# A change to a kernel

A Trainium2 kernel in raw Bass. Each change is traced through the code before it is run; then its result is given, and at the end why.

## The inputs

From the reference program:

~~~python
D_MODEL = 1024
BATCH = 1
SEQ = 256
DEPTH = 2
D_SSM = D_MODEL // 2
SSM_GROUP = 16
SSM_GROUPS = D_SSM // SSM_GROUP
SSM_STATE = 64
DT_MIN = 1e-3
DT_MAX = 1e-1
D_ATTN = D_MODEL - D_SSM
HEAD_DIM = 64
N_HEADS = D_ATTN // HEAD_DIM
MOBA_BLOCK = 256
MOBA_TOPK = 3
Q_CHUNK = 32
REL_BUCKETS = 32
REL_MAX_DIST = 128
CONV_WIDTH = 31
D_CONV = D_MODEL
FFN_HIDDEN = 2816
FFN_CONV_WIDTH = 3
N_EVEN = (DEPTH + 1) // 2
N_ODD = DEPTH // 2
EPS = 1e-6
_first_inputs = first_inputs
_narrow_inputs = first_inputs
GRID_W = 64
CTX_LEN = 256
N_MIXERS = 2
N_MLA = (DEPTH + 1) // 2
N_HYENA = DEPTH // 2
MLA_HEADS = 16
QK_NOPE = 64
QK_ROPE = 32
QK_DIM = QK_NOPE + QK_ROPE
V_HEAD = 64
Q_LORA = 512
KV_LORA = 256
ROPE_THETA = 10000.0
Q_BLOCK = 128
HY_BANDS = 16
HY_POS_DIM = 1 + 2 * HY_BANDS
HY_FILTER_HIDDEN = 64
HY_DECAY_SLOW = math.log(100.0) / 1.5
HY_DECAY_FAST = math.log(100.0) / 0.3
HY_FILTER_INIT = 0.02
D_FF = 2816
F32 = jnp.float32
_drawn_inputs = setup_inputs
def setup_inputs(seed=0):
    out = dict(first_inputs(seed))
    for name, value in second_inputs(seed + 1).items():
        if name != "x":
            out[name + "_2"] = value
    return out
def setup_inputs(seed=0):
    import zlib
    import numpy as np
    out = dict(_drawn_inputs(seed))
    spreads = {}
    factors = {'ctx_2': 8.0,
     'c_ctx_2': 8.0,
     'mod_b_2': 8.0,
     'norm_mix_g_2': 8.0,
     'norm_ffn_g_2': 22.964,
     'mla_w_dq_2': 8.0,
     'mla_g_q_2': 8.0,
     'mla_w_uq_2': 8.0,
     'mla_w_dkv_2': 6.514,
     'mla_g_kv_2': 8.0,
     'mla_w_uk_2': 8.0,
     'mla_w_uv_2': 6.418,
     'mla_w_o_2': 6.906,
     'hy_b_in_2': 8.0,
     'hy_conv_b_2': 8.0,
     'hy_f_b1_2': 4.041,
     'hy_f_freq1_2': 8.0,
     'hy_f_b2_2': 3.249,
     'hy_f_freq2_2': 8.0,
     'hy_decay_2': 4.539,
     'hy_b_out_2': 64.0,
     'ffn_conv_b_2': 61.019}
    for name, (base, spread) in spreads.items():
        noise = np.random.default_rng([zlib.crc32(name.encode()), seed]).standard_normal(out[name].shape)
        drawn = base * np.exp(spread * noise) if base else spread * noise
        out[name] = jnp.asarray(drawn.astype(out[name].dtype))
    for name, factor in factors.items():
        out[name] = (out[name] * factor).astype(out[name].dtype)
    return out
~~~

## The kernel

This version passes the check below. Parts that the changes do not touch are left out, as marked.

~~~python
import math
from contextlib import ExitStack
import numpy as np
import concourse.bass as bass
from concourse import mybir
F32 = mybir.dt.float32
F32R = mybir.dt.float32r
BF16 = mybir.dt.bfloat16
ALU = mybir.AluOpType
ACT = mybir.ActivationFunctionType
AX_X = mybir.AxisListType.X
P = 128
T = 256
D = 1024
DT = D // P
# ... lines 16 to 24 left out
TAPS = 31
PE_TAPS = 8
# ... lines 27 to 31 left out
MASKED = -1.0e30
# ... lines 33 to 39 left out
COL, _n = {}, 0
for _name, _rows in PAR:
    COL[_name] = _n
    _n += _rows
PAR_ROWS = _n
MOD_COLS = 384
MOD_BLOCKS = 6 * D // MOD_COLS
MOD_SLOTS = 6
PM_COLS = D
PM_FIRST = 16
PM_PIECES = 48
PM_SLOTS, PM_LATE = 8, 6
AB = (0, 1, 2, 4, 6, 3, 5, 7)
LATER_SLOTS = 6
def consts():
# ... lines 55 to 58 left out
    row, col = np.repeat(np.arange(T // 64, dtype=np.float32), 64), np.tile(np.arange(64, dtype=np.float32), T // 64)
# ... lines 60 to 100 left out
def weight_chunks(w):
    up_2 = w["ffn_w_up_2"]
    ffn = [dict(gate=w["ffn_w_gate"][i], up=w["ffn_w_up"][i], down=w["ffn_w_down"][i]) for i in range(2)]
# ... lines 104 to 132 left out
def laid_out(w):
# ... lines 134 to 146 left out
    bias = np.where(dist[:, :, None] >= 0, w["rel_bias"][bucket], np.float32(MASKED))
# ... lines 148 to 160 left out
        self.sem, self.n = sem, 0
# ... lines 162 to 165 left out
def build(nc, A, out):
    with ExitStack() as ctx:
# ... lines 168 to 170 left out
        def sem(name):
            if name not in names:
                names[name] = ctx.enter_context(nc.semaphore(name))
            return names[name]
# ... lines 175 to 182 left out
        par = sb("par", [P, PAR_ROWS])
# ... lines 184 to 188 left out
        ones = sb("ones", [P, P])
# ... lines 190 to 193 left out
        def at(off, *shape):
            n = int(np.prod(shape))
            assert off + n <= ARENA, (off, shape)
            v = arena[:, off:off + n]
            if len(shape) == 2:
                v = v.rearrange("p (a b) -> p a b", a=shape[0])
            if len(shape) == 3:
                v = v.rearrange("p (a b c) -> p a b c", a=shape[0], b=shape[1])
            return v
        HALF = DT // 2 * MOD_COLS
        START_SLOTS = 3
        mod_acc = [at(START_SLOTS * HALF + i * 2 * MOD_COLS, 2, MOD_COLS) for i in range(3)]
        ffn0 = START_SLOTS * HALF + 3 * 2 * MOD_COLS
        gate_c, up_c, gate_s, act_f = (at(ffn0 + 512 * i, 2, T) for i in range(4))
        FREE = ffn0 + 4 * 512
        mod_w = [at((0 if i < START_SLOTS else FREE - START_SLOTS * HALF) + i * HALF, DT // 2, MOD_COLS) for i in range(MOD_SLOTS)]
# ... lines 210 to 226 left out
        pm_w = [at(a, PM_COLS) for a in (0, 1024, 2048, 3072, E_TABLE + 1024, E_TABLE + ST * T + 1024)]
        pm_w += [raw[2][:, i * PM_COLS:(i + 1) * PM_COLS] for i in range(2)]
        pm_late = [raw[i // 2][:, i % 2 * PM_COLS:(i % 2 + 1) * PM_COLS] for i in range(PM_LATE)]
        c_raw = hf[:, 0:4, :].rearrange("p (e a) (b c) -> p e (a b) c", e=2, c=32)
        c_tmp = [hf[:, 4 + 2 * i:6 + 2 * i, :].rearrange("p a (b c) -> p (a b) c", c=32) for i in range(2)]
        padded = at(FREE, DT, T + TAPS - 1)
# ... lines 233 to 242 stand in the diff
        q_raw, k_pe, q_p = at(256, 4, T), at(2560, 2, T), at(3072, 4, T)
        rope_cos, rope_sin, turn_w = at(1280, T), at(1536, T), at(1792, P)
        c_q = at(6144, QL // P, T)
        c_kv = at(7168, KVL // P, 2, T)
        ctx_t = at(FREE + 2048, DT, T)
# ... lines 248 to 276 left out
        bank = [ctx.enter_context(nc.psum_tensor(f"bank{i}", [P, 512], F32)) for i in range(8)]
# ... lines 278 to 286 left out
        LAST_FFN = 3
        MB = {1: 0, 4: MOD_BLOCKS}
# ... lines 289 to 292 left out
        mod_landed = [sem(f"mod_landed{i}") for i in range(MOD_SLOTS)]
# ... lines 294 to 312 left out
        E_POOL = ST // 4
        def e_pair(v, link, g):
# ... lines 315 to 317 left out
            part = e_part[g >= E_POOL]
# ... lines 319 to 338 left out
        def column(name, k=0):
# ... lines 340 to 343 left out
        NORMS = [norm_of(x, column("norm_g", 0), 0, 0), norm_of(x, column("norm_g", 1), 0, 24),
# ... lines 345 to 347 left out
                 norm_of(c_q, column("mla_g_q_2"), kt=QL // P, width=QL, parts=q_parts)]
        for e in range(2):
            NORMS.append(norm_of(c_kv[:, :, e, :], column("mla_g_kv_2"), kt=KVL // P, width=KVL,
                                 parts=tuple(kv_part(v)[:, :, e, :] for v in (a_hi, a_lo))))
        NORMS += [norm_of(x, column("norm_ffn_g_2", 0), 3, 24), norm_of(x, column("norm_mix_g_2", 1), 4, 0),
                  norm_of(x, column("norm_ffn_g_2", 1), 4, 24), norm_of(x, column("final_g_2"), parts=None)]
# ... lines 354 to 367 left out
        def _(sp):
            def load(q, i=None):
                s = q % SLOTS
                more = 0 if i is None else 6 * i
                if q >= SLOTS:
                    sp.wait_ge(hi_done, q - SLOTS + 1 + more)
                    sp.wait_ge(lo_done, q - SLOTS + 1 + more)
                src = A["stream"][bass.ds(q + more, 1)].rearrange("o p n -> (o p) n")
                sp.dma_start(raw[s][:], src).then_inc(raw_landed[s], 16)
            def load_mod(m, i=None):
                more = 0 if i is None else 6 * i
                buf, landed, _, n = MOD_HALF[m]
                sp.wait_ge(sem("mod_used"), MOD_SLOTS + m - n + 1 + more)
                src = A["mod_stream"][bass.ds(m + more, 1)].rearrange("o p (k n) -> (o p) k n", k=DT // 2)
# ... lines 382 to 388 stand in the diff
                for c in range(c0, dict(stream)[name] if c1 is None else c1):
                    load(Q[name] + c)
            def load_ffn(f, b0):
                q = Q[f"ffn{f}"]
                load(q)
                load(q + 1)
                with sp.Fori(0, 5) as i:
                    for e in range(2):
                        for j in range(3):
                            load(q + 2 + 3 * e + j, i)
                            if b0 is not None:
                                if e == j == 0:
                                    sp.wait_ge(sem("h_ready"), H[FFN_NORM[f] + 1])
                                load_mod(2 * b0 + 3 * e + j, i)
                load(q + 32)
                if b0 is not None:
                    for kh in range(2):
                        load_mod(2 * b0 + 30 + kh)
            def load_pm(m):
                buf, landed, _ = PM_PIECE[m]
                first = 0 if m < PM_FIRST else PM_FIRST
                n = PM_LATE if first else PM_SLOTS
                if m >= first + n:
                    sp.wait_ge(sem("pm_used"), m - n + 1)
                sp.dma_start(buf, A["mod_pe"][m]).then_inc(landed, 16)
            def load_bias(h):
                if h >= 4:
                    sp.wait_ge(sem("scores_used"), h - 3)
                sp.dma_start(sq[:, 2 * (h % 4):2 * (h % 4) + 2, :], A["bias"][h].rearrange("p (t k) -> p t k", t=2))\
                    .then_inc(sem(f"bias_landed{h % 4}"), 16)
            for m in range(PM_FIRST):
                load_pm(m)
                if m == 11:
                    load_plain("ab_in", 0, 1)
            load_plain("ab_in", 1, 2)
            sp.wait_ge(sem("pm_used"), PM_FIRST)
            load_plain("ab_in", 2, 6)
            sp.wait_ge(sem("h_ready"), H[1])
            for h in range(4):
                load_bias(h)
            load_plain("ab_in", 6)
            load_plain("glu")
            load_plain("ab_out", 0, 2)
            sp.wait_ge(hi_done, Q["ab_out"] + 2)
            sp.wait_ge(lo_done, Q["ab_out"] + 2)
# ... lines 434 to 437 left out
                    load_bias(h + 3)
            sp.wait_ge(sem("pm_used"), PM_PIECES)
            for c in range(2, 4):
                load(Q["ab_out"] + c)
            load_ffn(0, MB[1])
            load_later(0, 6)
            load_plain("cm_in", 0, 6)
            load_later(6, 12)
            load_plain("cm_in", 6, 7)
            load_later(12, 18)
            load_plain("cm_in", 7)
            load_later(18, 20)
            load_plain("cm_out", 0, 1)
            load_later(20, 27)
            load_plain("cm_out", 1, 3)
            load_later(27, 48)
            load_plain("cm_out", 3)
            load_ffn(1, MB[4])
            for name in ("dq", "dkv"):
                load_plain(name)
                if name == "dq":
                    sp.wait_ge(sem("mod_used"), MOD_SLOTS + 4 * MOD_BLOCKS)
                    sp.dma_start(ctx_t, A["ctx_t"].rearrange("p (k t) -> p k t", k=DT)).then_inc(sem("ctx_landed"), 16)
                    for n, dst in (("rope_cos", rope_cos), ("rope_sin", rope_sin), ("turn", turn_w)):
                        sp.dma_start(dst, A[n]).then_inc(sem("rope_landed"), 16)
            for name in ("uq", "ukv", "mla_out"):
                load_plain(name)
            sp.wait_ge(sem("mla_scores"), 2 * MH)
            sp.dma_start(pos, A["hy_z"]).then_inc(sem("hy_net_landed"), 16)
            sp.dma_start(hy_w[0], A["hy_f_w1_2"][0]).then_inc(sem("hy_net_landed"), 16)
            sp.dma_start(hy_w[1], A["hy_f_w2_2"][0]).then_inc(sem("hy_net_landed"), 16)
            for i, n in enumerate(("hy_f_b1_2", "hy_f_freq1_2", "hy_f_b2_2", "hy_f_freq2_2")):
                sp.dma_start(hy_cols[0:HY_HID, i:i + 1], A[n].rearrange("a k -> k a")).then_inc(sem("hy_net_landed"), 16)
            load_ffn(2, None)
            for n, dst in (("dft", dft), ("idft", idft)):
                sp.dma_start(dst, A[n].rearrange("p (a b t) -> p a b t", a=2, b=2)).then_inc(sem("hy_landed"), 16)
            sp.dma_start(hy_cols[:, 4:6], A["hy_negt"]).then_inc(sem("hy_landed"), 16)
            sp.dma_start(decay, A["hy_decay_2"][0].partition_broadcast(P)).then_inc(sem("hy_landed"), 16)
            load_plain("hy_in", 0, 3)
            sp.wait_ge(sem("norm_sum"), 13)
            sp.dma_start(sq[0:HY_HID].rearrange("p a b -> p (a b)"), A["hy_f_w3_2"][0]).then_inc(sem("hy_w3_landed"), 16)
            load_plain("hy_in", 3, 12)
            load_plain("hy_out")
            load_ffn(3, None)
            for p in range(4):
                sp.wait_ge(sem("x_ready"), 20 + p + 1)
                sp.dma_start(out[:, 2 * p:2 * p + 2, :], tiles_of(x, p)).then_inc(sem("stored"), 16)
            sp.wait_ge(sem("stored"), 64)
# ... lines 486 to 503 left out
        def _(act):
            nxt = [0]
            def hi(q, i=None):
                s = q % SLOTS
                act.wait_ge(raw_landed[s], LANDED[q] + (0 if i is None else 32 * i))
                if q >= SLOTS:
                    act.wait_ge(chunk_done, q - SLOTS + 1 + (0 if i is None else 6 * i))
# ... lines 511 to 523 left out
            def norm_upper(n):
                v = NORMS[n]
                for p in range(v["kt"] // 2):
                    act.wait_ge(sem("scaled"), SCALED[n] + p + 1)
                    for k in range(2 * p, 2 * p + 2):
                        if v["l"] is None:
                            ins = nc.scalar.activation(v["parts"][0][:, k, :], hf[:, k, :], ACT.Copy)
                        else:
                            ins = nc.scalar.activation(v["parts"][0][:, k, :], hf[:, k, :], ACT.Identity,
                                                       bias=mod[:, v["l"], v["sh"] + k:v["sh"] + k + 1])
# ... lines 534 to 551 left out
            act.dma_start(par[:], A["par"]).then_inc(sem("par_landed"), 16)
# ... lines 553 to 557 left out
            nc.scalar.activation(silu_c[:], par[:, COL["c"]:COL["c"] + 24], ACT.Silu).then_inc(sem("silu_c_ready"), 1)
            act.wait_ge(sem("const_ready"), 1)
            nc.scalar.activation(silu_wide[:, :, 0], par[:, COL["c"]:COL["c"] + DT], ACT.Silu).then_inc(sem("wide_ready"), 1)
            nc.scalar.activation(cols_[:, 0, :], par[:, COL["log_dt"]:COL["log_dt"] + ST], ACT.Exp).then_inc(sem("dt_ready"), 1)
# ... lines 562 to 579 left out
            for c in range(8):
# ... lines 581 to 583 left out
                what, part = AB[c] // 2, AB[c] % 2
# ... lines 585 to 633 left out
            for n in range(UT):
                c0 = COL["ssm_glu_b"] + n
# ... lines 636 to 650 left out
            def ffn(f):
                last, two = f == LAST_FFN, f >= 2
# ... lines 653 to 655 left out
                def step(s, q, i=None):
# ... lines 657 to 659 left out
                    for e in range(2):
                        ins = nc.scalar.activation(gate_c[:, e, :], half(4, e), ACT.Identity,
                                                   scale=par[:, bass.ds(wb[center] + 2 * s + e, 1)],
                                                   bias=par[:, bass.ds(bb + 2 * s + e, 1)])
                    ins.then_inc(sem("tap_ready"), 1)
                    yield
                    if two:
# ... lines 667 to 669 left out
                        for e in range(2):
                            ins = nc.scalar.activation(up_c[:, e, :], half(5, e), ACT.Identity,
                                                       scale=par[:, bass.ds(wu[center] + 2 * s + e, 1)],
                                                       bias=par[:, bass.ds(bu_ + 2 * s + e, 1)])
# ... lines 674 to 710 left out
            def later_copy(g):
# ... lines 712 to 714 left out
                nc.scalar.activation(later_acc[g % 2], half(3, 0), ACT.Copy).then_inc(sem("later_copied"), 1)
            norm_x(2, 0)
            for p in range(4):
# ... lines 718 to 722 left out
                for e in range(2):
                    c0 = COL["cm_b_in"] + DT + 2 * p + e
# ... lines 725 to 727 left out
                for e in range(2):
                    for t in range(PE_TAPS):
                        n, c0 = e * PE_TAPS + t, COL["cm_dw_w"] + DT * (TAPS - PE_TAPS + t) + 2 * p + e
                        if p:
                            act.wait_ge(sem("diag_used"), 2 * PE_TAPS * (p - 1) + n + 1)
                        nc.scalar.activation(diag[n], ident[:], ACT.Copy, scale=par[:, c0:c0 + 1]).then_inc(sem("diag_ready"), 1)
# ... lines 734 to 862 left out
            for j, c in enumerate(HY):
# ... lines 864 to 867 left out
                for e in range(2):
                    c0 = COL["hy_b_in_2"] + 2 * c + e
# ... lines 870 to 879 left out
                if j in HY_FILTER:
                    n = HY_FILTER.index(j)
                    act.wait_ge(sem("filter_done"), n + 1)
                    for part, dst in enumerate((f_re, f_im)):
                        for ft in range(2):
                            ins = nc.scalar.activation(dst[:, ft, 512 * n:512 * n + 512], bank[2 * part + ft][:], ACT.Copy)
# ... lines 886 to 895 left out
            ffn(3)
            norm_x(FINAL_2, 16)
        @block.vector
        def _(dve):
# ... lines 900 to 903 left out
            def lo(q, i=None):
                s = q % SLOTS
                dve.wait_ge(hi_done, q + 1 + (0 if i is None else 6 * i))
# ... lines 907 to 910 left out
                    nxt[0] += 1
            nc.vector.memset(ones[:], 1.0)
# ... lines 913 to 924 stand in the diff
                    buf, landed, n, _ = MOD_HALF[2 * b + kh]
                    w = buf[:, kt % 4, :]
                    c = silu_c[:, c0 + kt:c0 + kt + 1]
# ... lines 928 to 948 stand in the diff
            dt, dec, mag, th, k_, r_ = (cols_[:, i, :] for i in range(6))
            sn, cs = cols_[:, 8, :], cols_[:, 9, :]
            abr, abi, den, n0, n1, cr, ci = (cols_[:, i, :] for i in (10, 11, 18, 19, 20, 21, 22))
            lr, li = (par[:, COL[n]:COL[n] + ST] for n in ("ssm_a_re", "ssm_a_im"))
# ... lines 953 to 956 left out
            def reduce_angle(dst, src, tmp):
# ... lines 958 to 962 left out
                link(nc.vector.tensor_scalar(tmp, src, float(1 / two_pi), magic, ALU.mult, ALU.add))
                link(nc.vector.tensor_scalar(tmp, tmp, magic, None, ALU.subtract))
                link(nc.vector.scalar_tensor_tensor(dst, tmp, -hi_, src, ALU.mult, ALU.add))
                link(nc.vector.scalar_tensor_tensor(dst, tmp, -mid, dst, ALU.mult, ALU.add))
                link(nc.vector.scalar_tensor_tensor(dst, tmp, -low, dst, ALU.mult, ALU.add))
# ... lines 968 to 970 left out
            link(nc.vector.tensor_scalar(r_, cols_[:, 6, :], float(np.pi / 2), None, ALU.add))
# ... lines 972 to 978 left out
            link(nc.vector.tensor_tensor(den, n0, n1, ALU.add))
            link(nc.vector.reciprocal(den, den))
            link(nc.vector.tensor_scalar(abr, abr, -1.0, None, ALU.add))
# ... lines 982 to 1001 left out
            for k in range(7):
# ... lines 1003 to 1005 left out
                chain_wait(square)
# ... lines 1007 to 1011 left out
            for k in range(4):
                m = 1 << k
                for e, p in ((e2, pows[k]), (e1, pows[4 + k])):
# ... lines 1015 to 1019 left out
                    ins = nc.vector.tensor_tensor(up[:, 1], pow_a[:, 1, :, 0:m], pow_b[:, 0, :, 0:m], ALU.add)
                    if k < 3 or e is e2:
# ... lines 1022 to 1030 stand in the diff
                c0, c1 = 8 * g0, 8 * g1
                bias = par[:, COL["mod_b"] + c0:COL["mod_b"] + c1]
                src = half(6, 0) if g0 == 0 else half(4, 1)
                link(nc.vector.tensor_tensor(mod[:, 0, c0:c1], src[:, c0:c1], bias, ALU.add))
# ... lines 1035 to 1038 left out
            def norm(n):
# ... lines 1040 to 1043 left out
                if v["l"] is not None:
                    sc = v["sh"] + 8
                    link(nc.vector.scalar_tensor_tensor(gains[:, n % 2, :], mod[:, v["l"], sc:sc + 8], 1.0, v["g"](0, DT), ALU.add, ALU.mult))
# ... lines 1047 to 1053 left out
                def lower(p):
                    dve.wait_ge(sem("upper_ready"), SCALED[n] + p + 1)
                    for k in range(2 * p, 2 * p + 2):
                        up, low = v["parts"][0][:, k, :].bitcast(F32), v["parts"][1][:, k, :]
                        if v["l"] is None:
                            ins = nc.vector.tensor_tensor(low, hf[:, k, :], up, ALU.subtract)
                        else:
                            ins = nc.vector.scalar_tensor_tensor(low, hf[:, k, :], mod[:, v["l"], v["sh"] + k:v["sh"] + k + 1], up,
                                                                 ALU.add, ALU.subtract)
# ... lines 1063 to 1101 left out
            def turned_back(j):
# ... lines 1103 to 1105 left out
                nc.vector.tensor_tensor(c_[:, 1, :], c_[:, 1, :], s_[:, 0, :], ALU.add).then_inc(sem("state_ready"), 1)
            def y_out(n):
                c0 = COL["ssm_d"] + n
                dve.wait_ge(sem("ssm_y_done"), 4 * n + 4)
                nc.vector.scalar_tensor_tensor(u_t[:, n, :], u_t[:, n, :], par[:, c0:c0 + 1], half(Y_BANK[n], 0),
                                               ALU.mult, ALU.add).then_inc(sem("y_ready"), 1)
            def head(h):
# ... lines 1113 to 1118 left out
                nc.vector.scalar_tensor_tensor(s, bank[3][:].rearrange("p (a b) -> p a b", a=2), HD ** -0.5,
                                               sq[:, 2 * (h % 4):2 * (h % 4) + 2, :], ALU.mult, ALU.add).then_inc(sem("scores_used"), 1)
# ... lines 1121 to 1186 left out
            def ffn(f, l, b0, c0):
                last, two = f == LAST_FFN, f >= 2
                q0, wb, wu, _, _ = ffn_columns(f)
                done = f * (FT // 2)
                def taps(dst, b, w, s):
                    n = [None, None]
                    shifts = ((0, 1), (2, -1)) if two else ((1, 1), (0, 2))
                    for k, (tap, d) in enumerate(shifts):
                        for e in range(2):
                            if k:
                                chain_wait(n[e])
                            o, src = (dst[:, e, d:], half(b, e)[:, 0:T - d]) if d > 0 else (dst[:, e, 0:T - 1], half(b, e)[:, 1:T])
                            ins = nc.vector.scalar_tensor_tensor(o, src, par[:, bass.ds(w[tap] + 2 * s + e, 1)], o, ALU.mult, ALU.add)
# ... lines 1200 to 1202 left out
                def step(s, q, i=None):
                    more_q = 0 if i is None else 6 * i
# ... lines 1205 to 1225 left out
                def run(s, q, nq, i, blocks):
                    g = step(s, q, i)
                    for k in range(3):
                        next(g)
# ... lines 1230 to 1236 stand in the diff
                next(g)
                lo(q0 + 4)
                next(g)
                if f == 2:
                    filter_angle(1)
                turns = 4 if last else 5
                start = chain.n
                per_turn = (8 if two else 4) + (3 * 7 if b0 is not None else 0)
# ... lines 1245 to 1250 left out
                more[0] = 0
                if last:
                    run(9, q0 + 26, q0 + 29, None, {})
# ... lines 1254 to 1260 stand in the diff
                    else:
                        dve.wait_ge(chunk_done, q0 + 33)
                    ins = nc.vector.scalar_tensor_tensor(x[:, k, :], half(k // 2, k % 2), mod[:, l, 40 + k:41 + k], x[:, k, :],
# ... lines 1264 to 1271 stand in the diff
                ins = nc.vector.tensor_copy(both_wide[:, :, i], silu_c[:, 8 + 8 * i:16 + 8 * i])
            ins.then_inc(sem("both_ready"), 1)
            ffn(0, 0, MB[1], 0)
            def layer(l):
                return [mod[:, l, 8 * i:8 * i + 8] for i in range(6)]
            def columns(name, k=0):
                return par[:, COL[name] + 8 * k:COL[name] + 8 * k + 8]
            def bias_to_x(name, l):
                link(nc.vector.tensor_tensor(g1b[:], mod[:, l, 16:24], columns(name), ALU.mult))
                for k in range(DT):
                    ins = nc.vector.tensor_scalar(x[:, k, :], x[:, k, :], g1b[:, k:k + 1], None, ALU.add)
                link(ins)
            def final_norm(n):
                norm_rstd(n)
                for k in range(DT):
# ... lines 1287 to 1292 stand in the diff
            def add_taps(p):
                dve.wait_ge(sem("diag_used"), 2 * PE_TAPS * (p + 1))
                h_ = hf[:, 2 * p:2 * p + 2, :]
                nc.vector.tensor_tensor(h_, h_, bank[p % 3][:].rearrange("p (a b) -> p a b", a=2), ALU.add).then_inc(sem("conv_out"), 1)
            for p in range(4):
                q, fill = Q["cm_in"] + 2 * p, FILL["cm_in"] + 2 * p
                lo_upto(q + 3)
                dve.wait_ge(sem("sig_ready"), p + 1)
                for e in range(2):
                    k = 2 * p + e
                    c0 = COL["cm_b_in"] + k
                    ins = nc.vector.scalar_tensor_tensor(padded[:, k, TAPS - 1:], half(4 + fill % 2, e), par[:, c0:c0 + 1], sig[:, e, :],
                                                         ALU.add, ALU.mult)
# ... lines 1306 to 1310 left out
                for e in range(2):
                    k = 2 * p + e
                    chain.on(nc.vector.tensor_scalar(hf[:, k, :], padded[:, k, 0:T], par[:, wt + k:wt + k + 1], par[:, bt + k:bt + k + 1],
                                                     ALU.mult, ALU.add))
                per = (TAPS - PE_TAPS - 1) // 2
                with dve.Fori(0, 2) as i:
                    more[0] = 2 * per * i
                    for t in range(per):
                        for e in range(2):
                            k = 2 * p + e
                            chain_wait(start + 2 * t + e + 1)
                            tap = per * i + t + 1
                            chain.on(nc.vector.scalar_tensor_tensor(hf[:, k, :], padded[:, k, bass.ds(tap, T)],
                                                                    par[:, bass.ds(wt + k + DT * tap, 1)], hf[:, k, :], ALU.mult, ALU.add))
                more[0] = 0
                chain.n = start + 2 * (TAPS - PE_TAPS)
# ... lines 1327 to 1332 stand in the diff
            for p in range(4):
                h_ = tiles_of(hf, p)
# ... lines 1335 to 1345 left out
            bias = par[:, COL["mod_b_2"]:COL["mod_b_2"] + 48]
            nc.vector.tensor_tensor(mod[:, 3, :], bank[3][:, T:T + 48], bias, ALU.add)
            link(nc.vector.tensor_tensor(mod[:, 2, 0:16], bank[3][:, T + 64:T + 80], bias[:, 0:16], ALU.add))
            add_to_x("cm_out", 1, 16)
            norm(4)
            lo_upto(Q["cm_out"] + 6)
# ... lines 1352 to 1357 stand in the diff
            for c in range(2):
                lo_upto(Q["dq"] + c + 3)
# ... lines 1360 to 1366 left out
            nc.vector.tensor_tensor(k_pe[:, 1, :], k_pe[:, 1, :], q_p[:, 0, :], ALU.add).then_inc(sem("k_pe_ready"), 1)
# ... lines 1368 to 1379 left out
            nc.vector.tensor_tensor(q_p, q_p, q_raw, ALU.add).then_inc(sem("q_pe_ready"), 1)
# ... lines 1381 to 1408 left out
            def product(n):
                dve.wait_ge(sem("spectrum"), n + 1)
                dve.wait_ge(sem("filter_ready"), 2)
                part = slice(512 * n, 512 * n + 512)
                for ft in range(2):
# ... lines 1414 to 1420 left out
                    chain_wait(real)
                    link(nc.vector.tensor_tensor(y_re[:, ft, part], p0, p1, ALU.subtract))
                    chain_wait(imag)
# ... lines 1424 to 1428 left out
            for j, c in enumerate(HY):
# ... lines 1430 to 1436 left out
                for tap, d in ((1, 0), (0, 1), (2, -1)):
                    for e in range(2):
# ... lines 1439 to 1442 left out
                        else:
                            chain_wait(n[e])
# ... lines 1445 to 1453 left out
                if j in HY_TAPS:
# ... lines 1455 to 1457 left out
                    for b in range(2):
                        part = slice(512 * b, 512 * b + 512)
# ... lines 1460 to 1469 left out
            for c in range(4):
                fill = FILL["hy_y"] + c
                dve.wait_ge(sem("hy_y_done"), c + 1)
                for e in range(2):
                    k = 2 * c + e
                    c0 = COL["hy_d_bias_2"] + k
                    ins = nc.vector.scalar_tensor_tensor(z_c[:, DT + k, :], z_c[:, 2 * DT + k, :], par[:, c0:c0 + 1],
                                                         half(4 + fill % 2, e), ALU.mult, ALU.add)
# ... lines 1478 to 1488 left out
            ffn(3, 4, None, None)
            final_norm(FINAL_2)
        @block.tensor
        def _(pe):
            def turn(out_, in_, n=P):
                return nc.tensor.transpose(out_, in_, ident[0:n, 0:n])
            def norm_pair(n, p):
                pairs = NORMS[n]["kt"] // 2
                pe.wait_ge(sem("sq_ready"), SQ[n] + p + 1)
                for k in range(2 * p, 2 * p + 2):
                    ins = nc.tensor.matmul(bank[7][:, 0:T], ones[:], sq[:, k, :], start=(k == 0), stop=(k == 2 * pairs - 1))
                if p == pairs - 1:
                    ins.then_inc(sem("norm_sum"), 1)
# ... lines 1502 to 1515 stand in the diff
                if kt == 0 and g > 2:
                    pm_turn(g - 1)
# ... lines 1518 to 1544 left out
            def three(out_, w_parts, h_parts, first, last, swap=False, **kw):
                pairs = ((0, 0), (0, 1), (1, 0))
                for n, (a, b) in enumerate(pairs):
                    l, r = (h_parts[b], w_parts[a]) if swap else (w_parts[a], h_parts[b])
                    ins = nc.tensor.matmul(out_, l, r, start=first and n == 0, stop=last and n == 2, **kw)
                return ins
            def chunk_ready(q, i=None):
                pe.wait_ge(lo_done, q + 1 + (0 if i is None else 6 * i))
# ... lines 1553 to 1663 left out
            def filter_layer(n):
                if n:
                    pe.wait_ge(sem("hy_hid"), 1)
# ... lines 1667 to 1673 stand in the diff
                    nc.tensor.matmul(bank[b][:], zeros[:, 0:P], zeros[:], start=True, stop=False, skip_group_check=True)
                def up_gate(s, q, i=None, staged=None):
                    more = 0 if i is None else 6 * i
                    for j in range(2):
# ... lines 1678 to 1682 left out
                        for n in range(2):
                            for k in range(DT):
                                if staged is not None and j + n == 0 and k % 2 == 0:
# ... lines 1686 to 1688 left out
                def down(s, q, i=None, last=False):
                    chunk_ready(q, i)
                    pe.wait_ge(sem("act_lo"), done + s + 1)
                    k0 = 0 if last else 2 * (((q - q0 - 4) // 3) % 2)
                    order = [(k, n) for k in range(2) for n in range(DT)]
                    if last:
                        order = [(k, n) for n in range(DT) for k in range(2)]
                    for k, n in order:
                        ins = three(half(n // 2, n % 2), w_at(q, k, 2, n * P), (a_hi[:, k0 + k, :], a_lo[:, k0 + k, :]),
                                    False, last and k == 1, skip_group_check=True)
                        if last and k == 1 and n % 2 and n < DT - 1:
# ... lines 1700 to 1702 left out
                if f == 2:
                    filter_layer(1)
                with pe.Fori(0, 5) as i:
# ... lines 1706 to 1719 stand in the diff
                    for ft in range(2):
                        for t in range(2):
                            ins = nc.tensor.matmul(bank[2 * part + ft][:], dft[:, part, t, ft * P:(ft + 1) * P],
# ... lines 1723 to 1728 stand in the diff
                    pe.wait_ge(sem("conv_out"), 1)
                for e in range(2):
                    for t in range(PE_TAPS):
# ... lines 1732 to 1735 left out
            def later_turn(g):
                pe.wait_ge(sem("later_copied"), g + 1)
                for i in range(2 if g < 2 else 1):
                    for n in range(2):
                        c = T + 64 * i + 8 * g + n
                        ins = nc.tensor.matmul(bank[3][:, c:c + 7:2], later_acc[g % 2][:, n * P:(n + 1) * P], ident[:, i:P:32],
                                               start=True, stop=True)
                ins.then_inc(sem("later_turned"), 1)
            def later(p):
                for m in later_pieces(p):
# ... lines 1746 to 1748 left out
                    pe.wait_ge(sem(f"later_landed{m % LATER_SLOTS}"), 16 * (m // LATER_SLOTS + 1))
                    for i in range(4):
                        ins = nc.tensor.matmul(half(3, 0)[32 * i:32 * i + 32, :], both_wide[:, kt, :], later_w[m % LATER_SLOTS][:, T * i:T * i + T],
# ... lines 1752 to 1755 left out
            for p in range(4):
                for c in range(2 * p, 2 * p + 2):
                    feature_chunk(Q["cm_in"] + c, FILL["cm_in"] + c, DT, h_hi, h_lo, staged=None if c else h_of(2))
# ... lines 1759 to 1764 stand in the diff
                pe.wait_ge(sem("conv_out"), k // 2 + 1)
                ins = nc.tensor.matmul(bank[6][:, 0:T], ones[:], hf[:, k, :], start=(k == 0), stop=(k == DT - 1))
            ins.then_inc(sem("mean_sum"), 1)
            later(5)
# ... lines 1769 to 1777 stand in the diff
                    norm_sum(7)
            pe.wait_ge(sem("h_ready"), H[8])
            for c in range(2):
# ... lines 1781 to 1852 left out
                if h:
                    mla_values(h - 1)
# ... lines 1855 to 1861 stand in the diff
                if j in HY_TAPS:
                    t = HY_TAPS.index(j)
# ... lines 1864 to 1895 left out
            for c in range(4):
# ... lines 1897 to 1899 left out
                for e in range(2):
                    k = 2 * c + e
                    for part, y in enumerate((y_re, y_im)):
                        for ft in range(2):
                            ins = nc.tensor.matmul(half(4 + fill % 2, e), y[:, ft, k * P:(k + 1) * P], idft[:, part, ft, :],
# ... lines 1905 to 1911 stand in the diff
    from concourse.bass_utils import run_bass_kernel_spmd
    nc = bacc.Bacc("TRN2", target_bir_lowering=False, num_devices=1, dynamic_dma_scratch_size=1024)
# ... lines 1914 to 1923 left out
~~~

## The check

Each version is built for the chip and then run in the instruction-level simulator with its race detector on. The run must end, and the outputs must be finite and agree with the reference within bounds. A version can fail by a data race, a semaphore race, a deadlock, NaN or inf, wrong values, a read of memory that it has not written, or a refusal by the build. The simulator fills memory that was never written with NaN and refuses most reads of bytes that still belong to an earlier tile.

## Change 1, to the kernel above

~~~diff
--- before.py
+++ after.py
@@ -233,10 +233,11 @@
         sig = at(FREE + DT * (T + TAPS - 1), 2, T)
         mean = at(FREE + DT * (T + TAPS - 1) + 512, T)
         diag = [at(ffn0 + i * P, P) for i in range(2 * PE_TAPS)]
-        LATER = FREE + START_SLOTS * HALF
-        later_w = [at(LATER + i * PM_COLS, PM_COLS) for i in range(LATER_SLOTS)]
-        later_acc = [at(LATER + LATER_SLOTS * PM_COLS + i * T, T) for i in range(2)]
-        both_wide = at(LATER + LATER_SLOTS * PM_COLS + 2 * T, DT, 32)
+        later_w = [at(i * PM_COLS, PM_COLS) for i in range(LATER_SLOTS)]
+        later_acc = [at(LATER_SLOTS * PM_COLS + i * T, T) for i in range(2)]
+        MOD_KEEP = FREE + START_SLOTS * HALF
+        mod_keep = at(MOD_KEEP, MOD_BLOCKS * MOD_COLS)
+        both_wide = at(MOD_KEEP + MOD_BLOCKS * MOD_COLS, DT, 32)
         v_mla = at(0, 2 * KEYS // T, D)
         Q_HEADS = 8704
         q_head, k_head = at(Q_HEADS, MH, T), at(Q_HEADS + MH * T, MH, KEYS)
@@ -382,7 +383,9 @@
                 sp.dma_start(buf, src).then_inc(landed, 16)
             def load_later(m0, m1):
                 for m in range(m0, m1):
-                    if m >= LATER_SLOTS:
+                    if m < LATER_SLOTS:
+                        sp.wait_ge(sem("mod_used"), MOD_SLOTS + 2 * MOD_BLOCKS)
+                    else:
                         sp.wait_ge(sem("later_used"), m - LATER_SLOTS + 1)
                     sp.dma_start(later_w[m % LATER_SLOTS], A["mod_later"][m]).then_inc(sem(f"later_landed{m % LATER_SLOTS}"), 16)
             def load_plain(name, c0=0, c1=None):
@@ -913,12 +916,11 @@
             nc.vector.memset(eps[:], EPS).then_inc(sem("mod_used"), MOD_SLOTS)
             nc.vector.memset(silu_wide, 0.0)
             nc.vector.memset(zeros[:], 0.0).then_inc(sem("const_ready"), 1)
-            def mod_block(b, c0, i=None, merge=False):
+            def mod_block(b, c0, i=None):
                 per = 0 if i is None else i
-                ring = mod_acc
-                acc = ring[b % len(ring)]
-                if b >= len(ring):
-                    dve.wait_ge(sem("mod_turned"), b - len(ring) + 1 + 3 * per)
+                part = mod_acc[b % len(mod_acc)]
+                k0 = b % MOD_BLOCKS * MOD_COLS
+                parts = [mod_keep[:, bass.ds(k0 + 3 * MOD_COLS * per, MOD_COLS)], part[:, 1, :]]
                 last = [None, None]
                 for kt in range(DT):
                     kh, e = kt // 4, kt % 2
@@ -928,21 +930,20 @@
                     if kt % 4 == 0:
                         dve.wait_ge(landed, n + 16 * per)
                     if kt < 2:
-                        ins = nc.vector.tensor_scalar(acc[:, e, :], w, c, None, ALU.mult)
+                        ins = nc.vector.tensor_scalar(parts[e], w, c, None, ALU.mult)
                     else:
                         if last[e] is None:
                             dve.wait_ge(sem("mod_used"), MOD_SLOTS + 2 * b + 1 + 6 * per)
                         else:
                             chain_wait(last[e])
-                        ins = nc.vector.scalar_tensor_tensor(acc[:, e, :], w, c, acc[:, e, :], ALU.mult, ALU.add)
-                    if kt == DT // 2 - 1 or kt == DT - 1 and not merge:
+                        ins = nc.vector.scalar_tensor_tensor(parts[e], w, c, parts[e], ALU.mult, ALU.add)
+                    if kt == DT // 2 - 1:
                         ins.then_inc(sem("mod_used"), 1)
                         last[e] = None
                     else:
                         last[e] = chain.on(ins)
-                if merge:
-                    chain_wait(last[1])
-                    nc.vector.tensor_tensor(acc[:, 0, :], acc[:, 0, :], acc[:, 1, :], ALU.add).then_inc(sem("mod_used"), 1)
+                chain_wait(last[1])
+                nc.vector.tensor_tensor(parts[0], parts[0], parts[1], ALU.add).then_inc(sem("mod_used"), 1)
             more = [0]
             def chain_wait(n):
                 dve.wait_ge(chain.sem, n + more[0])
@@ -1022,9 +1023,9 @@
                         link(ins)
             ins.then_inc(sem("powers_ready"), 1)
             dve.wait_ge(sem("powers_ready"), 1)
-            def mod_out(l, b, name, row, first=0, last=48):
+            def mod_out(l, b, name, first=0, last=48):
                 dve.wait_ge(sem("mod_turned"), b)
-                bias = par[:, COL[name] + row + first:COL[name] + row + last]
+                bias = par[:, COL[name] + 48 + first:COL[name] + 48 + last]
                 link(nc.vector.tensor_tensor(mod[:, l, first:last], bank[6][:, first:last], bias, ALU.add))
             def first_mod_out(g0, g1):
                 dve.wait_ge(sem("pm_turned"), g1)
@@ -1230,7 +1231,7 @@
                         if nq + k < NQ or i is not None:
                             lo(nq + k, i)
                         if b0 is not None and k in blocks:
-                            mod_block(b0 + blocks[k], c0, i, merge=True)
+                            mod_block(b0 + blocks[k], c0, i)
                 g = step(0, q0)
                 next(g)
                 lo(q0 + 3)
@@ -1254,7 +1255,7 @@
                     run(10, q0 + 29, q0 + 32, None, {})
                 nxt[0] = q0 + 35
                 if b0 is not None:
-                    mod_block(b0 + 15, c0, merge=True)
+                    mod_block(b0 + 15, c0)
                 for k in range(DT):
                     if k < DT - 2:
                         dve.wait_ge(sem("down_done"), 3 * f + k // 2 + 1)
@@ -1264,8 +1265,6 @@
                                                          ALU.mult, ALU.add)
                     if k % 2:
                         ins.then_inc(sem("x_ready"), 1)
-                if b0 is not None:
-                    mod_out((1, 4)[f], b0 + MOD_BLOCKS, ("mod_b", "mod_b_2")[f], 48)
             nc.vector.memset(both_wide, 0.0).then_inc(sem("both_zero"), 1)
             dve.wait_ge(sem("both_zero"), 1)
             for i in range(2):
@@ -1287,6 +1286,7 @@
                     ins = nc.vector.scalar_tensor_tensor(x[:, k, :], x[:, k, :], NORMS[n]["g"](k), rstd[:], ALU.mult, ALU.mult)
                     if k % 2:
                         ins.then_inc(sem("x_ready"), 1)
+            mod_out(1, 6, "mod_b", 0, 18)
             norm(2)
             nc.vector.memset(padded[:, :, 0:TAPS - 1], 0.0)
             wt, bt = COL["cm_dw_w"], COL["cm_dw_b"]
@@ -1327,6 +1327,8 @@
                 chain_wait(chain.n)
                 if p:
                     add_taps(p - 1)
+                else:
+                    mod_out(1, 16, "mod_b", 18, 48)
             add_taps(3)
             dve.wait_ge(sem("mean_sum"), 1)
             link(nc.vector.tensor_scalar(mean, bank[6][:, 0:T], 1.0 / D, None, ALU.mult))
@@ -1352,6 +1354,7 @@
             ffn(1, 1, MB[4], 8)
             final_norm(FINAL)
             norm(6)
+            mod_out(4, 32, "mod_b_2")
             lo_upto(Q["dkv"])
             dve.wait_ge(sem("ctx_landed"), 16)
             norm(7)
@@ -1502,14 +1505,12 @@
             def norm_sum(n):
                 for p in range(NORMS[n]["kt"] // 2):
                     norm_pair(n, p)
-            def mod_turn(b, column, i=None, parts=2):
-                ring = mod_acc
-                pe.wait_ge(sem("mod_used"), MOD_SLOTS + 2 * b + 2 + (0 if i is None else 6 * i))
-                for n in range(3):
-                    for e in range(parts):
-                        ins = nc.tensor.matmul(bank[6][:, bass.ds(column + n, 1)], ring[b % len(ring)][:, e, n * P:(n + 1) * P], ones[:, 0:1],
-                                               start=(e == 0), stop=(e == parts - 1))
-                ins.then_inc(sem("mod_turned"), 1)
+            def mod_turn(b0, blocks):
+                for b in blocks:
+                    pe.wait_ge(sem("mod_used"), MOD_SLOTS + 2 * (b0 + b) + 2)
+                    for n in range(3 * b, 3 * b + 3):
+                        ins = nc.tensor.matmul(bank[6][:, n:n + 1], mod_keep[:, n * P:(n + 1) * P], ones[:, 0:1], start=True, stop=True)
+                    ins.then_inc(sem("mod_turned"), 1)
             pe.wait_ge(sem("const_ready"), 1)
             def pm_piece(m):
                 g, kt = m // 8, m % 8
@@ -1667,7 +1668,7 @@
                 else:
                     pe.wait_ge(sem("hy_net_landed"), 16 * 7)
                 nc.tensor.matmul(bank[6][0:HY_HID, 0:T], hy_w[n], (pos, hid[0])[n], start=True, stop=True).then_inc(sem("hy_mlp"), 1)
-            def ffn(f, b0):
+            def ffn(f, b0=None):
                 q0 = Q[f"ffn{f}"]
                 done = f * (FT // 2)
                 for b in range(4):
@@ -1706,14 +1707,10 @@
                     for e in range(2):
                         s, q = 2 * i + 1 + e, q0 + 2 + 3 * e
                         up_gate(s, q, i)
-                        if b0 is not None and e:
-                            mod_turn(b0 + 1, 9 * i + 3, i, parts=1)
                         down(s - 1, q + 2, i)
-                        if b0 is not None:
-                            mod_turn(b0 + 2 * e, 9 * i + 6 * e, i, parts=1)
+                if f == 0:
+                    mod_turn(b0, range(2, 6))
                 down(10, q0 + 32, last=True)
-                if b0 is not None:
-                    mod_turn(b0 + 15, 45, parts=1)
             ffn(0, MB[1])
             def spectrum(sources, s_):
                 for part in range(2):
@@ -1723,6 +1720,7 @@
                                                    sources[part][:, t, 512 * s_:512 * s_ + 512], start=(t == 0), stop=(t == 1))
                 return ins
             norm_sum(2)
+            mod_turn(MB[1], (0, 1))
             def conv_taps(p):
                 pe.wait_ge(bank_free, FILL["cm_in"] + 2 * p + 2)
                 if p == 3:
@@ -1759,6 +1757,8 @@
                 if p:
                     conv_taps(p - 1)
                     later(p)
+                else:
+                    mod_turn(MB[1], range(6, 16))
             conv_taps(3)
             later(4)
             for k in range(DT):
@@ -1769,9 +1769,11 @@
             later_turn(5)
             norm_sum(LAYER_NORM)
             projection("cm_out", 4, h_of(LAYER_NORM))
-            ffn(1, MB[4])
+            ffn(1)
             norm_sum(5)
+            mod_turn(MB[4], range(0, 8))
             norm_sum(6)
+            mod_turn(MB[4], range(8, 16))
             for c in range(2):
                 feature_chunk(Q["dq"] + c, FILL["dq"] + c, DT, h_hi, h_lo, staged=None if c else h_of(6))
                 if c == 0:
@@ -1855,7 +1857,7 @@
             mla_values(MH - 1)
             projection("mla_out", 11, part_of("mla_out"))
             filter_layer(0)
-            ffn(2, None)
+            ffn(2)
             norm_sum(12)
             for j in range(len(HY)):
                 feature_chunk(Q["hy_in"] + j, FILL["hy_in"] + j, DT, h_hi, h_lo, staged=None if j else h_of(12))
@@ -1905,7 +1907,7 @@
                                                    start=(part + ft == 0), stop=(part + ft == 2))
                 ins.then_inc(sem("hy_y_done"), 1)
             projection("hy_out", 13, part_of("hy_out"))
-            ffn(3, None)
+            ffn(3)
             norm_sum(14)
 def kernel(**inputs):
     import concourse.bacc as bacc
~~~

### Trace

1. The diff, in order.
- Layout: `later_w`, `later_acc` move to arena columns 0 up; new `mod_keep`; `both_wide` moves behind it.
- SP `load_later`: pieces m < LATER_SLOTS now wait `mod_used` >= MOD_SLOTS + 2 * MOD_BLOCKS.
- DVE `mod_block`: no `mod_turned` wait; even partial goes to `mod_keep`, odd one to `mod_acc[b % 3][:, 1]`; always merged.
- `mod_out`: row fixed at 48; calls move out of `ffn` to before norm(2), after cm_in p = 0, and after norm(6).
- The two `mod_block` calls lose `merge=True`.
- PE `mod_turn`: batch form reading `mod_keep`, writing bank 6 columns 0..47; calls move.
- PE `ffn` takes a default for b0; f == 0 turns blocks 2..5 before the last `down`.

2. Columns. HALF = 4 * 384 = 1536. mod_w slots 0..2 take 0..4608, mod_acc 4608..6912, ffn0 = 6912, FREE = 8960, mod_w slots 3..5 take 8960..13568. MOD_KEEP = 13568, its 6144 columns end at 19712, and both_wide ends at 19968. The old layout ended at 13568 + 6144 + 512 + 256 = 20480, so the arena holds the new one.

3. Does `padded`, `sig`, `mean` or `ctx_t` touch mod_keep? padded is 8960..11248, mean ends at 12016, ctx_t is 11008..13056. All stay below 13568. `k_head` runs from 12800 across mod_keep, but the part of it that is filled from ukv products comes later: PE issues them after `mod_turn(MB[4], range(8, 16))`, and matmuls complete in program order.

4. `mod_block` counts. The increments per block are one at kt = 3 and one at the merge, so two, as before. Blocks 0..14 give 6 + 30 = 36; block 15 gives 38. Links on `chain` per block: kt = 0,1,2,4,5,6,7 = 7, which agrees with `3 * 7` for three blocks a turn.

5. Reuse of `mod_acc[b % 3][:, 1]`: block b + 3 writes what block b's merge reads, with the `mod_turned` wait gone. At kt = 4, block b + 1 waits `mod_used` >= MOD_SLOTS + 2 * (b + 1) + 1, which counts the merge of b. So the read is over before b + 3.

6. Does the move of later_w to 0..6144 overwrite live halves? It covers mod_w slots 0..2 and two mod_acc entries. The new wait, 6 + 32 = 38, is met only by the merge of block 15, so the bytes are free when it passes. What remains is whether SP can afford to stand there.

7. The SP program near that place is `load_ffn(0, MB[1])`, `load_later(0, 6)`, `load_plain("cm_in", 0, 6)`. `load_ffn` issues q0, q0 + 1, then 5 * 6 chunks q0 + 2..q0 + 31, then q0 + 32, then the halves 30 and 31 of block 15. Chunks q0 + 33 and on are cm_in and are issued only after `load_later(0, 6)`. In the old version the first six later pieces had no wait, so SP ran straight on to cm_in.

8. Which chunks does DVE split before block 15? Before the loop, `lo(q0 + 3)` and `lo(q0 + 4)` close the set q0..q0 + 4, five chunks. Each turn calls `run` twice, and each `run` does `lo(nq + k, i)` for k = 0..2; inside the loop the guard `nq + k < NQ or i is not None` is always true. The printed calls `run(9, q0 + 26, q0 + 29, ...)` and `run(10, q0 + 29, q0 + 32, ...)` show nq = q + 3.
- Turn 0: q0 + 5..q0 + 10.
- Turn 2: q0 + 17..q0 + 22.
- Turn 4: q0 + 29..q0 + 34.

The loop's call lines themselves are left out, but 5 + 5 * 6 = 35 matches `nxt[0] = q0 + 35` printed right after it. So with f = 0 DVE runs lo(q0 + 33) and lo(q0 + 34) in turn 4, before `mod_block(b0 + 15, c0)`, which follows `nxt[0] = q0 + 35`.

9. Can lo(q0 + 33) finish? It waits `hi_done` >= q0 + 34. The ACT `hi` for that chunk first waits `raw_landed[s]` >= LANDED[q0 + 33], which only SP's `load` of cm_in chunk 0 can bring. `chunk_done` and the slot number do not matter, since that DMA has not been issued.

10. Closing the circle with values. SP stands at piece m = 0 of `load_later` for `mod_used` >= 38. DVE stands in turn 4 with `mod_used` at most 36, waiting for hi of cm_in chunk 0. ACT waits for the DMA of that chunk. PE increments neither `mod_used` nor `raw_landed`. No other engine issues the stream chunks in printed code: `load` is SP's. The wait cycle is SP -> DVE -> ACT -> SP, with no dependence on timing.

11. Could block 15 come sooner? The `blocks` argument covers three blocks a turn, fifteen in five turns, and the sixteenth has its own call after the loop. That call follows both lo's in DVE's in-order program. The question closes against the kernel.

12. ffn(1) for comparison: after it SP goes to `load_plain("dq")` first and only then waits `mod_used` >= 6 + 64. The two chunks DVE splits ahead come from dq, if dq has at least two; the PE loop `for c in range(2)` over dq says it does. The ctx wait therefore sits after the look-ahead chunks, and the new later wait sits before them.

13. PE turns. In ffn 0, `mod_turn(b0, range(2, 6))` needs `mod_used` up to 6 + 10 + 2 = 18, reachable in the loop. Its 12 columns, 6..17, are part of `mod_out(1, 6, "mod_b", 0, 18)`, and `mod_turn(MB[1], (0, 1))` adds 0..5 for a count of 6. Then ten more make 16, and sixteen in the next layer make 32. The counts are consistent. PE's `norm_sum(2)` ahead of blocks 0, 1 needs only x, and DVE reads the first 18 columns before norm(2)'s gains. Bank 6 also takes `mean_sum` later, after DVE has passed its wait for 16 turns.

14. Weighing. The layout, counts and batch turns hold where the lines are printed. The one fault is the placement of the wait for block 15 ahead of the cm_in loads that block 15's engine needs first. It is certain on every schedule and is met at the end of the first ffn, before the new later loads start. No race or wrong value is expected before it. The forecast is that the version hangs.

Verdict before the run: it deadlocks (chance of passing: 4 in 100).

### Result

The version deadlocked.

~~~text
DeadlockException: Deadlock detected!
simulate(): machine quiescent with 44 timeline(s) still parked — deadlock:
  core 0 I-1274: parked on SemWait { wait: SyncWait { sync_type: semaphore, id: 101, ant_name: Some("raw_landed1"), wait_mode: sem_ge_reg, wait_value: None, wait_reg: Some("Activation_tmp_1263") }, receive_overhead_ns: 4 }
  core 0 I-314: parked on SemWait { wait: SyncWait { sync_type: semaphore, id: 128, ant_name: Some("mod_used"), wait_mode: sem_ge_imm, wait_value: Some(38), wait_reg: None }, receive_overhead_ns: 0 }
  core 0 I-3666: parked on SemWait { wait: SyncWait { sync_type: semaphore, id: 103, ant_name: Some("hi_done"), wait_mode: sem_ge_reg, wait_value: None, wait_reg: Some("DVE_tmp_3663") }, receive_overhead_ns: 7 }
  core 0 I-8753: parked on SemWait { wait: SyncWait { sync_type: semaphore, id: 230, ant_name: Some("act_lo"), wait_mode: sem_ge_imm, wait_value: Some(11), wait_reg: None }, receive_overhead_ns: 29 }
[cut]
~~~

## Trying a fix

Step 10 found this circle: I-314 is SP at `mod_used` 38, the `raw_landed1` wait is ACT's, the `hi_done` wait DVE's; PE's `act_lo` 11 only trails. The message is cut. Two `cm_in` chunks must be issued before the first later pieces.

~~~diff
--- before.py
+++ after.py
@@ -444,6 +444,7 @@
                 load(Q["ab_out"] + c)
             load_ffn(0, MB[1])
+            load_plain("cm_in", 0, 2)
             load_later(0, 6)
-            load_plain("cm_in", 0, 6)
+            load_plain("cm_in", 2, 6)
             load_later(6, 12)
             load_plain("cm_in", 6, 7)
~~~

DVE gets chunks q0 + 33 and q0 + 34, reaches block 15 and raises `mod_used` to 38 without any later piece. The wait stays, so the overlaid halves remain protected. If ACT asks for a third chunk early, the circle returns; ffn(1), with only dq's two chunks ahead of its wait, speaks against that. A fault in the moved turns or in left-out lines could still show, which is the larger risk. Chance of passing: 84 in 100.

The patched version passed the check.

The run confirms that two look-ahead chunks are enough and that `later_w` may lie over the used halves in the simulator; the patched version was not run on a chip. The patch cures the fault and keeps the wait and the new layout. It gives up only the place of the first six later pieces ahead of cm_in chunks 0 and 1. That ACT needs no third chunk early rested on left-out lines.

## Why change 1 failed

The rule comes from the code: SP issues in program order, so a wait there holds back all loads behind it, including those that the engine raising the count needs first. Before the change, the first six later pieces had no wait and SP ran on to cm_in. A chip would hang too: the Trainium skill's page on debugging hangs names unsatisfiable semaphore waits as a cause.

The trace in hindsight. The forecast of the trace was right, and steps 7 to 10 decided it.

Step 5 is false in "At kt = 4, block b + 1 waits". At kt = 3 only `last[1]` becomes None, so kt = 4 takes `chain_wait(last[0])` and the `mod_used` wait falls at kt = 5. Its conclusion about block b + 3 still holds.

Step 3 rests on left-out lines for the filling of `k_head`. Step 8 infers the in-loop `run` calls, which are left out; the pass with two chunks issued ahead supports it. The patched version settles, for the simulator only, the doubts about layout, counts and turns in steps 2 to 6, 12 and 13.

To carry over. When a wait is added to a queue that issues loads in order, list the later loads on that queue and check that the engine which must meet the wait does not need any of them first, its look-ahead past the current phase included.
